# Two layers of bidirectional SSD, cross attention, differential attention and layer norm

A Trainium2 kernel in Tile, and a series of changes to it. Each change is traced through the code, then its result is given.

`build` first records a list of functions for both layers, and `emit` then runs that list in order while `ahead` loads each 4 KiB-per-partition weight unit into `wr` and splits it into `wh` and `wl` two units early. Each layer runs the state-space branch, cross attention, differential attention and the output projection with its norm. The branch pools `ssdp`, `crossp` and `diffp` open one after another over the same SBUF space, and the output stage works inside `diffp`. TensorE writes projections into the `pj` banks, other products into `pm`, and transposes and column sums into `pt`; ScalarE and VectorE read the banks out to SBUF, and the SP queue issues the DMAs. Order comes from recorded accesses to tiles: a reader waits for its writer, and a new tile waits until a slot of its tag, or its address in a reused pool, has been released by all accessors of the earlier tile.

## The inputs

The reference program's inputs, by name, type and shape:

~~~text
x: float32 [1, 512, 1024]
mem: float32 [1, 256, 1024]
positions: int32 [1, 512]
w_in: float32 [2, 1024, 14400]
conv_w: float32 [2, 5, 3072]
conv_b: float32 [2, 3072]
dt_bias: float32 [2, 2, 32]
a_log: float32 [2, 2, 32]
d_skip: float32 [2, 32]
ssd_norm_w: float32 [2, 2048]
diff_lam: float32 [2, 4, 64]
diff_norm_w: float32 [2, 128]
w_mem_kv: float32 [2, 1024, 2048]
w_br_ssd: float32 [2, 2048, 1024]
w_br_diff: float32 [2, 1024, 1024]
w_br_cross: float32 [2, 1024, 1024]
gate_b: float32 [2, 3, 1024]
w_out: float32 [2, 1024, 1024]
ln_g: float32 [2, 1024]
ln_b: float32 [2, 1024]
~~~

## The kernel

This version passes the check below.

~~~python
import math
from contextlib import ExitStack
import numpy as np
import concourse.bass as bass
import concourse.bacc as bacc
import concourse.tile as tile
from concourse import mybir
from concourse.bass_utils import run_bass_kernel_spmd
F32 = mybir.dt.float32
F32R = mybir.dt.float32r
I32 = mybir.dt.int32
AF = mybir.ActivationFunctionType
ALU = mybir.AluOpType
AX = mybir.AxisListType
PSUM = bass.MemoryType.PSUM
DRAM = bass.MemoryType.DRAM
P = 128
S = 512
D = 1024
KC = D // P
NL = 2
M = 256
EPS = 1e-5
ALPHA = (2 * NL) ** 0.25
NH = 32
UZ, UXS, UB, UC, UQ, UK, UV, UDG, UCQ, UCG, UGL = 0, 16, 32, 36, 40, 48, 56, 64, 72, 80, 88
UMK, UMV, UBS, UBD, UBC, UO, NU = 112, 120, 128, 144, 152, 160, 168
PCW, PCB, PNW, PGB, PDN, PLG, PLB, PDS, NP_ = 0, 120, 144, 160, 184, 185, 193, 201, 217
CID, CTF, CTB, CON, CMK, CINV, CSG, NCST = 0, 128, 256, 384, 512, 768, 769, 770
AHEAD = {(0, 1): [(2, 0)], (0, 2): [(2, 1)], (0, 3): [(2, 2)], (1, 1): [(2, 3)], (1, 3): [(2, 4)],
         (2, 1): [(1, 0)], (2, 3): [(1, 1)], (3, 1): [(1, 2)], (3, 3): [(1, 3)]}
def bc(ap, shape):
    return ap.broadcast_to(shape)
class Net:
    def __init__(self, ctx, tc, a, out):
        self.tc, self.nc, self.a, self.out = tc, tc.nc, a, out
        self.plan = []
        E = ctx.enter_context
        pool = tc.tile_pool
        self.cp = E(pool(name="cp", bufs=1))
        self.wp = E(pool(name="wp", bufs=2))
        self.xp = E(pool(name="xp", bufs=1))
        self.dp = E(pool(name="dp", bufs=2, space=DRAM))
        self.pj = E(pool(name="pj", bufs=3, space=PSUM))
        self.pm = E(pool(name="pm", bufs=3, space=PSUM))
        self.pt = E(pool(name="pt", bufs=2, space=PSUM))
        self.n = 0
    def t(self, pool, shape, tag, dt=F32, bufs=None):
        self.n += 1
        kw = {} if bufs is None else {"bufs": bufs}
        return pool.tile(shape, dt, tag=tag, name=f"{tag}_{self.n}", **kw)
    def bank(self, pool, tag):
        return self.t(pool, [P, 512], tag)
    def tt(self, out, a, b, op, eng=None):
        (eng or self.nc.vector).tensor_tensor(out=out, in0=a, in1=b, op=op)
    def stt(self, out, a, s, b, op0, op1):
        self.nc.vector.scalar_tensor_tensor(out=out, in0=a, scalar=s, in1=b, op0=op0, op1=op1)
    def ts(self, out, a, s1, op0, s2=None, op1=None, eng=None):
        kw = {} if op1 is None else {"op1": op1}
        (eng or self.nc.vector).tensor_scalar(out=out, in0=a, scalar1=s1, scalar2=s2, op0=op0, **kw)
    def act(self, out, a, f=AF.Copy, **kw):
        self.nc.scalar.activation(out=out, in_=a, func=f, **kw)
    def split(self, h, l, x):
        self.act(h, x)
        self.tt(l, x, h, ALU.subtract)
    def mm(self, out, a, b, first=True, last=True):
        self.nc.tensor.matmul(out=out, lhsT=a, rhs=b, start=first, stop=last)
    def mm3(self, out, ah, al, bh, bl, first, last):
        self.mm(out, al, bh, first, False)
        self.mm(out, ah, bl, False, False)
        self.mm(out, ah, bh, False, last)
    def tr(self, out, x):
        self.nc.tensor.transpose(out=out, in_=x, identity=self.ident)
    def rsqrt(self, pool, x, n):
        y = self.t(pool, [P, n], "rs_y")
        u = self.t(pool, [P, n], "rs_u")
        q = self.t(pool, [P, n], "rs_q")
        self.ts(q.bitcast(I32), x.bitcast(I32), 1, ALU.logical_shift_right)
        self.ts(y.bitcast(I32), q.bitcast(I32), -1.0, ALU.mult, float(0x5F3759DF), ALU.add)
        self.ts(u, x, -0.5, ALU.mult)
        for _ in range(3):
            self.tt(q, y, y, ALU.mult)
            self.tt(q, q, u, ALU.mult)
            self.stt(y, q, 1.5, y, ALU.add, ALU.mult)
        return y
    def T(self, fn, unit=None):
        self.plan.append((unit, fn))
    def emit(self, look_raw=2, look=2):
        units = [u for u, _ in self.plan if u is not None]
        raws, done, k = {}, {}, 0
        def ahead(upto_raw, upto):
            for i in range(len(raws), min(upto_raw, len(units))):
                r = self.t(self.wp, [P, 1024], "wr", bufs=2)
                self.nc.sync.dma_start(out=r, in_=self.a["wu"][units[i][0], units[i][1]])
                raws[i] = r
            for i in range(len(done), min(upto, len(units))):
                h = self.t(self.wp, [P, 1024], "wh", F32R, bufs=3)
                l = self.t(self.wp, [P, 1024], "wl", F32R, bufs=3)
                self.split(h, l, raws[i])
                done[i] = (h, l)
        ahead(1, 1)
        self.setup()
        for u, fn in self.plan:
            ahead(k + look_raw + (u is not None), k + look + (u is not None))
            if u is None:
                fn()
            else:
                fn(*done[k])
                k += 1
    def proj(self, wh, wl, rh=None, rl=None, n=512):
        rh, rl = (self.xh, self.xl) if rh is None else (rh, rl)
        ps = self.bank(self.pj, "pj")
        for k in range(KC):
            c = slice(k * P, (k + 1) * P)
            h, l = (rh[k], rl[k]) if isinstance(rh, list) else (rh[:, k, :], rl[:, k, :])
            self.mm3(ps[:, :n], wh[:, c], wl[:, c], h, l, k == 0, k == KC - 1)
        return ps[:, :n]
    def setup(self):
        nc, a = self.nc, self.a
        cst = self.t(self.cp, [P, NCST], "cst")
        self.ident = cst[:, CID:CID + P]
        self.tf = cst[:, CTF:CTF + P]
        self.tb = cst[:, CTB:CTB + P]
        self.ones = cst[:, CON:CON + P]
        self.msk = cst[:, CMK:CMK + 2 * P].rearrange("p (d q) -> p d q", d=2)
        self.xh = self.t(self.xp, [P, KC, S], "xh", F32R)
        self.xl = self.t(self.xp, [P, KC, S], "xl", F32R)
        with self.tc.tile_pool(name="s0", bufs=1, reuse_waits="tile") as sp:
            for k in range(KC):
                x0 = self.t(sp, [P, S], "x0", bufs=KC)
                nc.sync.dma_start(out=x0, in_=a["xT"][:, k, :])
                self.split(self.xh[:, k, :], self.xl[:, k, :], x0)
        nc.sync.dma_start(out=cst, in_=a["cst"])
        self.cst = cst
    def rope_tables(self, sp, tag):
        nc, cst = self.nc, self.cst
        MAGIC = 1.5 * 2.0 ** 23
        self.cos = self.t(self.cp, [P, S], "cos")
        self.sin = self.t(self.cp, [P, S], "sin")
        t0, t1 = (self.t(sp, [P, 4, S], tag) for _ in range(2))
        pi = t0[:, 0, :].bitcast(I32)
        nc.sync.dma_start(out=pi, in_=self.a["pos"].broadcast_to([P, S]))
        ang, m, m1 = (t0[:, i, :] for i in (1, 2, 3))
        r, k, tot = (t1[:, i, :] for i in (0, 1, 2))
        nc.vector.tensor_copy(out=ang, in_=pi)
        self.ts(ang, ang, cst[:, CINV:CINV + 1], ALU.mult)
        def bits(v, n):
            f, e = math.frexp(v)
            return math.ldexp(round(f * 2 ** n), e - n)
        tau = 2.0 * math.pi
        tau_lo = 2.4492935982947064e-16
        p1 = bits(tau, 12)
        p2 = bits(tau - p1, 12)
        p3 = tau - p1 - p2 + tau_lo
        def rnd(o, x, s):
            self.ts(o, x, s, ALU.mult, MAGIC, ALU.add)
            self.ts(o, o, MAGIC, ALU.subtract)
        def wrap(x):
            rnd(k, x, 1.0 / tau)
            for part in (p1, p2, p3):
                self.stt(x, k, -part, x, ALU.mult, ALU.add)
        rnd(m, ang, 1.0 / 4096.0)
        self.stt(tot, m, -4096.0, ang, ALU.mult, ALU.add)
        wrap(tot)
        rnd(m1, m, 1.0 / 1024.0)
        self.stt(m, m1, -1024.0, m, ALU.mult, ALU.add)
        for mult, e in ((m, 12), (m1, 22)):
            c = math.remainder(2.0 ** e, tau)
            c -= tau_lo * round((2.0 ** e - c) / tau)
            c1 = bits(c, 12)
            c2 = bits(c - c1, 12)
            c3 = c - c1 - c2
            self.ts(r, mult, c1, ALU.mult)
            wrap(r)
            for part in (c2, c3):
                self.stt(r, mult, part, r, ALU.mult, ALU.add)
            self.tt(tot, tot, r, ALU.add)
        wrap(tot)
        lim = 3.1415925
        self.ts(r, tot, 0.5, ALU.mult)
        self.ts(tot, tot, lim, ALU.min, -lim, ALU.max)
        self.act(self.sin, tot, AF.Sin)
        self.ts(self.sin, self.sin, cst[:, CSG:CSG + 1], ALU.mult)
        self.act(r, r, AF.Sin)
        self.tt(r, r, r, ALU.mult)
        self.ts(self.cos, r, -2.0, ALU.mult, 1.0, ALU.add)
    def layer_params(self, l):
        nc, a = self.nc, self.a
        pr = self.t(self.cp, [P, NP_], "pr", bufs=2)
        nc.sync.dma_start(out=pr, in_=a["pk"][l])
        self.par = pr
        self.hgb = self.t(self.cp, [P, 24], "hgb", bufs=2)
        self.ts(self.hgb, pr[:, PGB:PGB + 24], 0.5, ALU.mult)
        self.hcw = self.t(self.cp, [P, 144], "hcw", bufs=2)
        self.ts(self.hcw, pr[:, PCW:PCW + 144], 0.5, ALU.mult)
    def mem_kv(self, l):
        def load(mp, big="mhl", raw="m0", out="mo", tmp="mv"):
            self.mp = mp
            self.mtags = out, tmp
            m = self.t(mp, [P, 2, KC, M], big, F32R, bufs=1)
            self.mh, self.ml = m[:, 0], m[:, 1]
            for k in range(0, KC, 2):
                m0 = self.t(mp, [P, 2, M], raw, bufs=2)
                self.nc.sync.dma_start(out=m0, in_=self.a["memT"][:, k:k + 2, :])
                self.split(self.mh[:, k:k + 2, :], self.ml[:, k:k + 2, :], m0)
            self.dk = [self.t(self.dp, [KC, P, 2, M], f"dkv{i}") for i in range(2)]
        def job(i, j):
            def f(wh, wl):
                x = self.proj(wh, wl, self.mh, self.ml, M)
                if i:
                    v = self.t(self.mp, [P, M], self.mtags[1], bufs=2)
                    self.act(v, x)
                    x = self.bank(self.pt, "pt")[:, :M]
                    for k in range(2):
                        self.tr(x[:, k * P:(k + 1) * P], v[:, k * P:(k + 1) * P])
                o = self.t(self.mp, [P, 2, M], self.mtags[0], F32R, bufs=2)
                self.split(o[:, 0, :], o[:, 1, :], x)
                self.nc.sync.dma_start(out=self.dk[i][j], in_=o.bitcast(F32))
            return f, (l, (UMV if i else UMK) + j)
        return load, job
    def dt_tables(self, l):
        nc, a, sp = self.nc, self.a, self.xp
        scr = self.t(self.sp, [P, 4 * S], "yh")
        scw = self.t(self.sp, [P, 4 * S], "yl", F32R)
        at = [0]
        def take(n, c=None):
            o = scr[:, at[0]:at[0] + n]
            at[0] += n
            return o if c is None else o.rearrange("p (c h) -> p c h", c=c)
        w = take(KC * 64, KC)
        nc.sync.dma_start(out=w, in_=a["wdt"][l])
        wh = scw[:, :KC * 64].rearrange("p (k h) -> p k h", k=KC)
        wl = scw[:, KC * 64:2 * KC * 64].rearrange("p (k h) -> p k h", k=KC)
        self.split(wh, wl, w)
        al = take(64)
        nc.sync.dma_start(out=al, in_=a["alog"][l:l + 1].broadcast_to([P, 64]))
        db = take(64)
        nc.sync.dma_start(out=db, in_=a["dtb"][l:l + 1].broadcast_to([P, 64]))
        self.act(al, al, AF.Exp)
        N = 256
        ps = self.bank(self.pj, "pj")
        for k in range(KC):
            self.mm3(ps[:64], wh[:, k, :], wl[:, k, :], self.xh[:, k, :], self.xl[:, k, :], k == 0, k == KC - 1)
        xc = self.t(self.sp, [64, S], "acc", bufs=2)
        self.act(xc, ps[:64])
        pt = self.bank(self.pt, "pt")
        for c in range(4):
            self.nc.tensor.transpose(out=pt[:, c * 64:(c + 1) * 64], in_=xc[:, c * P:(c + 1) * P],
                                     identity=self.ident[:64, :64])
        x = take(256, 4)
        self.tt(x, pt[:, :N].rearrange("p (c h) -> p c h", c=4), bc(db[:, None, :], [P, 4, 64]), ALU.add)
        e = take(256, 4)
        z = take(256, 4)
        z2 = take(256, 4)
        self.act(e, x, AF.Abs)
        self.act(e, e, AF.Exp, scale=-1.0)
        self.ts(z, e, 2.0, ALU.add)
        nc.vector.reciprocal(out=z, in_=z)
        self.tt(z, z, e, ALU.mult)
        self.tt(z2, z, z, ALU.mult)
        self.ts(e, z2, 2.0 / 17.0, ALU.mult)
        for i in range(15, 1, -2):
            self.stt(e, e, 2.0 / i, z2, ALU.add, ALU.mult)
        self.stt(z, e, 2.0, z, ALU.add, ALU.mult)
        dt = self.dt = self.t(sp, [P, 4, 64], "dt")
        self.stt(dt, x, 0.0, z, ALU.max, ALU.add)
        da = take(256, 4)
        self.stt(da, dt, -1.0, bc(al[:, None, :], [P, 4, 64]), ALU.mult, ALU.mult)
        cum = self.cum = self.t(sp, [P, 4, 64], "cum")
        wst = self.wst = self.t(sp, [P, 4, 64], "wst")
        dtot = self.dtot = self.t(sp, [P, 4, 64], "dtot")
        pc = self.bank(self.pm, "pm")
        pv = pc.rearrange("p (d c h) -> p d c h", d=4, c=4)
        for d, tri in ((0, self.tf), (1, self.tb)):
            self.mm(pv[:, d], tri, da[:, :, d * 32:(d + 1) * 32])
            self.act(cum[:, :, d * 32:(d + 1) * 32], pv[:, d])
        for d in range(2):
            self.mm(pv[:, 2 + d], self.ones, da[:, :, d * 32:(d + 1) * 32])
            ds_ = slice(d * 32, (d + 1) * 32)
            self.tt(wst[:, :, ds_], pv[:, 2 + d], cum[:, :, ds_], ALU.subtract)
            self.act(dtot[:, :, ds_], pv[:, 2 + d], AF.Exp)
        self.act(wst, wst, AF.Exp)
        self.tt(wst, wst, dt, ALU.mult)
        bi = self.bias = self.t(sp, [P, 4, 64], "bias")
        self.ts(bi, dt, 1e-37, ALU.max)
        self.act(bi, bi, AF.Ln)
        self.tt(bi, bi, cum, ALU.subtract)
        pt = self.bank(self.pt, "pt")
        for c in range(4):
            self.tr(pt[:64, c * P:(c + 1) * P], cum[:, c, :])
        cT = self.t(self.sp, [64, 2, S], "eb", bufs=2)
        self.act(cT[:, 0, :], pt[:64, :])
        self.act(cT[:, 1, :], pt[:64, :], AF.Exp)
        self.dab = self.t(self.dp, [64, S], "dab")
        self.deb = self.t(self.dp, [64, S], "deb")
        nc.sync.dma_start(out=self.dab, in_=cT[:, 0, :])
        nc.sync.dma_start(out=self.deb, in_=cT[:, 1, :])
    def conv(self, ps, ci, out):
        sp = self.sp
        acc = self.t(sp, [P, S], "acc", bufs=2)
        th = self.t(sp, [P, S], "th", bufs=2)
        cw = lambda j: self.hcw[:, ci * 5 + j:ci * 5 + j + 1]
        self.act(acc, ps, AF.Identity, scale=cw(2), bias=self.hcw[:, 120 + ci:121 + ci])
        for j in (-2, -1, 1, 2):
            o, i = slice(max(0, -j), S - max(0, j)), slice(max(0, j), S - max(0, -j))
            self.stt(acc[:, o], ps[:, i], cw(2 + j), acc[:, o], ALU.mult, ALU.add)
        self.act(th, acc, AF.Tanh)
        self.stt(out, th, 1.0, acc, ALU.add, ALU.mult)
    def ssd(self, l):
        nc = self.nc
        def begin():
            self.layer_params(l)
            self.br = self.t(self.xp, [P, KC, S], "mrg")
            self.sp_ctx = ExitStack()
            sp = self.sp = self.sp_ctx.enter_context(self.tc.tile_pool(name="ssdp", bufs=1, reuse_waits="tile"))
            self.sqa = self.t(sp, [P, S], "sqa")
            nc.gpsimd.memset(self.sqa, 0.0)
        def bpart(g):
            def f(wh, wl):
                self.bC = self.t(self.sp, [P, S], "bC")
                self.conv(self.proj(wh, wl), 16 + g, self.bC)
                pt = self.bank(self.pt, "pt")
                for c in range(4):
                    self.tr(pt[:, c * P:(c + 1) * P], self.bC[:, c * P:(c + 1) * P])
                self.bT = self.t(self.sp, [P, S], "bT")
                self.act(self.bT, pt)
            return f
        def cpart(g):
            def f(wh, wl):
                self.cC = self.t(self.sp, [P, S], "cC", bufs=2)
                self.conv(self.proj(wh, wl), 20 + g, self.cC)
                pg = self.bank(self.pm, "pm")
                for c in range(4):
                    q = slice(c * P, (c + 1) * P)
                    self.mm(pg[:, q], self.bC[:, q], self.cC[:, q])
                self.gs = self.t(self.sp, [P, 4, P], "gs", bufs=2)
                self.act(self.gs, pg.rearrange("p (c q) -> p c q", c=4))
                self.xsT = self.t(self.sp, [P, 4, S], "xsT", bufs=2)
                self.xsC = {}
            return f
        def xpart(g, b):
            def f(wh, wl):
                xc = self.xsC[b] = self.t(self.sp, [P, S], f"xsC{b}")
                self.conv(self.proj(wh, wl), 4 * g + b, xc)
                pt = self.bank(self.pt, "pt")
                for c in range(4):
                    self.tr(pt[:, c * P:(c + 1) * P], xc[:, c * P:(c + 1) * P])
                self.act(self.xsT[:, :, b * P:(b + 1) * P], pt.rearrange("p (c e) -> p c e", c=4))
            return f
        def states(g):
            def f():
                sp = self.sp
                self.prev = {}
                for d, order in ((0, (0, 1, 2)), (1, (3, 2, 1))):
                    hs = slice(d * 32 + g * 8, d * 32 + g * 8 + 8)
                    old = None
                    for c in order:
                        xw = self.t(sp, [P, 8, 64], "xw", bufs=2)
                        self.tt(xw, self.xsT[:, c, :].rearrange("p (h e) -> p h e", h=8),
                                bc(self.wst[:, c, hs, None], [P, 8, 64]), ALU.mult)
                        ps = self.bank(self.pm, "pm")
                        self.mm(ps, self.bT[:, c * P:(c + 1) * P], xw)
                        pv = self.t(sp, [P, 8, 64], f"prev{d}{c}")
                        psv = ps.rearrange("p (h e) -> p h e", h=8)
                        if old is None:
                            self.act(pv, psv)
                        else:
                            self.tt(pv, old, bc(self.dtot[:, c, hs, None], [P, 8, 64]), ALU.mult)
                            self.tt(pv, pv, psv, ALU.add)
                        old = pv
                        self.prev[d, c + 1 if d == 0 else c - 1] = pv.rearrange("p h e -> p (h e)")
            return f
        def zpart(g, b):
            def f(wh, wl):
                ps = self.proj(wh, wl)
                th = self.t(self.sp, [P, S], "th", bufs=2)
                self.act(th, ps, AF.Tanh, scale=0.5)
                self.sz = self.t(self.sp, [P, S], "sz", bufs=2)
                self.stt(self.sz, th, 1.0, ps, ALU.add, ALU.mult)
            return f
        def ypart(g, b):
            def f():
                sp = self.sp
                if b == 0:
                    self.yh = self.t(sp, [P, 4, S], "yh", F32R)
                    self.yl = self.t(sp, [P, 4, S], "yl", F32R)
                eb = self.t(sp, [P, 2, S], "eb", bufs=2)
                for hh in range(2):
                    h = g * 8 + 2 * b + hh
                    src = self.deb.rearrange("(d h) q -> h d q", d=2)[h:h + 1]
                    nc.sync.dma_start(out=eb[hh * 64:(hh + 1) * 64], in_=src.broadcast_to([64, 2, S]))
                for d, cs in ((0, (1, 2, 3)), (1, (0, 1, 2))):
                    ps = self.bank(self.pm, "pm")
                    for c in cs:
                        q = slice(c * P, (c + 1) * P)
                        self.mm(ps[:, q], self.prev[d, c][:, b * P:(b + 1) * P], self.cC[:, q])
                    q = slice(cs[0] * P, (cs[2] + 1) * P)
                    self.tt(eb[:, d, q], ps[:, q], eb[:, d, q], ALU.mult)
                py = self.bank(self.pm, "pm")
                for hh in range(2):
                    h = g * 8 + 2 * b + hh
                    ab = self.t(sp, [P, 2, 4, P], "ab", bufs=2)
                    src = self.dab.rearrange("(d h) q -> h d q", d=2)[h:h + 1]
                    nc.sync.dma_start(out=ab.rearrange("p d c q -> p d (c q)"), in_=src.broadcast_to([P, 2, S]))
                    self.tt(ab, ab, bc(self.msk[:, :, None, :], [P, 2, 4, P]), ALU.min)
                    for d in range(2):
                        for c in range(4):
                            j = 32 * d + h
                            self.act(ab[:, d, c, :], ab[:, d, c, :], AF.Exp, bias=self.bias[:, c, j:j + 1])
                    self.tt(ab[:, 0], ab[:, 0], ab[:, 1], ALU.add)
                    m = self.t(sp, [P, 4, P], "m", bufs=2)
                    self.tt(m, ab[:, 0], self.gs, ALU.mult)
                    for c in range(4):
                        e = slice(b * P + hh * 64, b * P + hh * 64 + 64)
                        self.mm(py[hh * 64:(hh + 1) * 64, c * P:(c + 1) * P], self.xsT[:, c, e], m[:, c, :])
                y = self.t(sp, [P, S], "y", bufs=2)
                self.stt(y, self.xsC[b], self.par[:, PDS + 4 * g + b:PDS + 4 * g + b + 1], py, ALU.mult, ALU.add)
                self.tt(y[:, P:], y[:, P:], eb[:, 0, P:], ALU.add)
                self.tt(y[:, :3 * P], y[:, :3 * P], eb[:, 1, :3 * P], ALU.add)
                self.tt(y, y, self.sz, ALU.mult)
                nw = self.par[:, PNW + 4 * g + b:PNW + 4 * g + b + 1]
                self.act(self.yh[:, b, :], y, scale=nw)
                self.stt(self.yl[:, b, :], y, nw, self.yh[:, b, :], ALU.mult, ALU.subtract)
                sq = self.t(sp, [P, S], "sq", bufs=1)
                self.act(sq, y, AF.Square)
                self.tt(self.sqa, self.sqa, sq, ALU.add, nc.gpsimd)
            return f
        def wpart(g, u):
            def f(wh, wl):
                yh, yl = self.yhl[g]
                for i in range(2):
                    ps = self.bank(self.pj, "pj")
                    for k in range(4):
                        c = slice(k * 256 + i * P, k * 256 + (i + 1) * P)
                        self.mm3(ps, wh[:, c], wl[:, c], yh[:, k, :], yl[:, k, :], k == 0, k == 3)
                    o = self.br[:, 2 * u + i, :]
                    if g == 0:
                        self.act(o, ps)
                    else:
                        self.tt(o, o, ps, ALU.add)
            return f
        def keep(g):
            def f():
                self.yhl = {g: (self.yh, self.yl)}
            return f
        def norm():
            sp = self.sp
            pt = self.bank(self.pt, "pt")
            for c in range(4):
                self.mm(pt[:, c:c + 1], self.sqa[:, c * P:(c + 1) * P], self.ones[:, 0:1])
            ms = self.t(sp, [P, 4], "ms")
            self.ts(ms, pt[:, 0:4], 1.0 / 2048.0, ALU.mult, 4.0 * EPS, ALU.add)
            r = self.rsqrt(sp, ms, 4)
            pr = self.bank(self.pm, "pm")
            for c in range(4):
                self.mm(pr[:, c * P:(c + 1) * P], bc(r[:, c:c + 1], [P, P]), self.ident)
            self.rB = self.t(sp, [P, S], "acc", bufs=2)
            self.act(self.rB, pr)
        def gpart(j):
            def f(wh, wl):
                self.gt[j] = self.gate(self.sp, wh, wl, 0, j, "th" if j % 4 < 2 else "sz")
            return f
        def fin(j):
            def f():
                t, o = self.gt.pop(j), self.br[:, j, :]
                self.stt(t, t, 1.0, self.rB, ALU.add, ALU.mult)
                self.tt(o, o, t, ALU.mult)
            return f
        def close():
            self.mrg = self.br
            self.sp_ctx.close()
        ahead = AHEAD
        self.ahead_gates = {ij for v in ahead.values() for ij in v}
        self.dgt = {}
        self.T(begin)
        for g in range(4):
            jobs = [(bpart(g), (l, UB + g)), (cpart(g), (l, UC + g))]
            jobs += [(xpart(g, b), (l, UXS + 4 * g + b)) for b in range(4)]
            for i, (fn, u) in enumerate(jobs):
                self.T(fn, u)
                if g == 0 and i == 2:
                    self.T(lambda: self.dt_tables(l))
                if g and i > 1:
                    self.T(wpart(g - 1, i - 2), (l, UBS + 4 * (g - 1) + i - 2))
            self.T(states(g))
            for b in range(4):
                self.T(zpart(g, b), (l, UZ + 4 * g + b))
                self.T(ypart(g, b))
                for i, j in ahead.get((g, b), ()):
                    self.gate_ahead(l, i, j, lambda: self.sp, "tg")
            self.T(keep(g))
        self.gt = {}
        self.T(norm)
        for j in range(3):
            self.T(gpart(j), (l, UGL + j))
        for u in range(4):
            self.T(wpart(3, u), (l, UBS + 12 + u))
        for j in range(KC):
            if j + 3 < KC:
                self.T(gpart(j + 3), (l, UGL + j + 3))
            self.T(fin(j))
        self.T(close)
    def gate(self, pool, wh, wl, i, j, tag, bufs=2):
        ps = self.proj(wh, wl)
        t = self.t(pool, [P, S], tag, bufs=bufs)
        self.act(t, ps, AF.Tanh, scale=0.5, bias=self.hgb[:, 8 * i + j:8 * i + j + 1])
        return t
    def gate_ahead(self, l, i, j, pool, tag):
        def f(wh, wl):
            t = self.gate(pool(), wh, wl, i, j, tag)
            d = self.dgt[i, j] = self.t(self.dp, [P, S], f"dgt{i}{j}")
            self.nc.sync.dma_start(out=d, in_=t)
        self.T(f, (l, UGL + 8 * i + j))
    def branch_out(self, l, pool, i, ub, y, tags, after=None):
        st = {}
        def g(j):
            def f(wh, wl):
                st[j] = self.gate(pool(), wh, wl, i, j, tags[j // 2])
            return f
        def r(j):
            def f():
                st[j] = self.t(pool(), [P, S], tags[j // 2], bufs=2)
                self.nc.sync.dma_start(out=st[j], in_=self.dgt.pop((i, j)))
            return f
        def b(j):
            def f(wh, wl):
                yh, yl = y()
                ps = self.proj(wh, wl, yh, yl)
                t = st.pop(j)
                self.stt(t, t, 1.0, ps, ALU.add, ALU.mult)
                o = self.mrg[:, j, :]
                self.tt(o, o, t, ALU.add)
            return f
        for j in range(KC):
            if (i, j) in self.ahead_gates:
                self.T(r(j))
            else:
                self.T(g(j), (l, UGL + 8 * i + j))
        for j in range(KC):
            self.T(b(j), (l, ub + j))
            if after is not None:
                self.T(lambda j=j: after(j))
    def cross(self, l):
        nc = self.nc
        def begin():
            self.cp_ctx = ExitStack()
            cp = self.crp = self.cp_ctx.enter_context(self.tc.tile_pool(name="crossp", bufs=2, reuse_waits="tile"))
            if load is not None:
                load(cp, raw="cpp")
                self.rope_tables(cp, "cw")
            self.cy = [self.t(cp, [P, KC, S], f"cy{i}", F32R, bufs=1) for i in range(2)]
            self.mkv, self.cw = {}, {}
        def fetch(i, h):
            def f():
                t = self.mkv[i] = self.t(self.crp, [P, 2, 2, M], f"mkv{i}", F32R)
                nc.sync.dma_start(out=t.bitcast(F32), in_=self.dk[i][2 * h:2 * h + 2].rearrange("j p s m -> p j s m"))
            return f
        def qpart(h, i):
            def f(wh, wl):
                if i == 0:
                    self.cq = self.t(self.crp, [P, 2, 2, S], "cq", F32R)
                ps = self.proj(wh, wl)
                self.split(self.cq[:, 0, i, :], self.cq[:, 1, i, :], ps)
            return f
        def att(h):
            def f():
                cp = self.crp
                cq, mk = self.cq, self.mkv[0]
                cw = self.cw[h] = self.t(cp, [P, 2, 2, S], "cw", F32R)
                for qp in range(2):
                    ps = self.bank(self.pm, "pm")
                    for i in range(2):
                        q = slice((2 * qp + i) * P, (2 * qp + i + 1) * P)
                        for k in range(2):
                            self.mm3(ps[:, i * M:(i + 1) * M], cq[:, 0, k, q], cq[:, 1, k, q],
                                     mk[:, k, 0, :], mk[:, k, 1, :], k == 0, k == 1)
                    mx = self.t(cp, [P, 2], "cmx")
                    sm = self.t(cp, [P, 2], "csm")
                    psv = ps.rearrange("p (i m) -> p i m", i=2)
                    nc.vector.reduce_max(out=mx, in_=psv, axis=AX.X)
                    self.ts(mx, mx, -1.0 / 16.0, ALU.mult)
                    p = self.t(cp, [P, 2, M], "cpp")
                    for i in range(2):
                        self.act(p[:, i, :], psv[:, i, :], AF.Exp, scale=1.0 / 16.0, bias=mx[:, i:i + 1],
                                 accum_out=sm[:, i:i + 1])
                    nc.vector.reciprocal(out=sm, in_=sm)
                    for i in range(2):
                        self.ts(p[:, i, :], p[:, i, :], sm[:, i:i + 1], ALU.mult, 0.5, ALU.mult)
                    pt = self.bank(self.pt, "pt")
                    for k in range(2):
                        for i in range(2):
                            self.tr(pt[:, (2 * k + i) * P:(2 * k + i + 1) * P], p[:, i, k * P:(k + 1) * P])
                    q = slice(2 * qp * P, 2 * (qp + 1) * P)
                    self.split(cw[:, 0, :, q], cw[:, 1, :, q], pt.rearrange("p (k q) -> p k q", k=2))
            return f
        def opart(h, i):
            def f(wh, wl):
                cp, mv = self.crp, self.mkv[1]
                j = 2 * h + i
                ps = self.proj(wh, wl)
                th = self.t(cp, [P, S], "cth")
                self.act(th, ps, AF.Tanh, scale=0.5)
                self.stt(th, th, 1.0, ps, ALU.add, ALU.mult)
                po = self.bank(self.pm, "pm")
                for k in range(2):
                    e = slice(k * P, (k + 1) * P)
                    self.mm3(po, mv[:, i, 0, e], mv[:, i, 1, e], self.cw[h][:, 0, k, :], self.cw[h][:, 1, k, :],
                             k == 0, k == 1)
                self.tt(th, th, po, ALU.mult)
                self.split(self.cy[0][:, j, :], self.cy[1][:, j, :], th)
            return f
        load, job = self.mem_kv(l) if l == 0 else (None, None)
        def kv(i, h):
            if job is not None:
                for j in range(2):
                    self.T(*job(i, 2 * h + j))
            self.T(fetch(i, h))
        self.T(begin)
        for h in range(5):
            if h < 4:
                for i in range(2):
                    self.T(qpart(h, i), (l, UCQ + 2 * h + i))
                kv(0, h)
            if h:
                for i in range(2):
                    self.T(opart(h - 1, i), (l, UCG + 2 * (h - 1) + i))
            if h < 4:
                self.T(att(h))
                kv(1, h)
        self.branch_out(l, lambda: self.crp, 2, UBC, lambda: self.cy, ("cth", "cpp", "cq", "cw"))
        self.T(lambda: self.cp_ctx.close())
    def diff(self, l):
        nc = self.nc
        lam0 = 0.8 - 0.6 * math.exp(-0.3 * l)
        def begin():
            self.df_ctx = ExitStack()
            fp = self.fp = self.df_ctx.enter_context(self.tc.tile_pool(name="diffp", bufs=2, reuse_waits="tile"))
            self.dy = [self.t(fp, [P, KC, S], f"dy{i}", F32R, bufs=1) for i in range(2)]
            lq = self.t(fp, [P, 4, 64], "lq", bufs=1)
            nc.sync.dma_start(out=lq, in_=self.a["lam"][l:l + 1].broadcast_to([P, 4, 64]))
            lp = self.t(fp, [P, 2, 64], "lp", bufs=1)
            lv = lq.rearrange("p (i j) e -> p i j e", j=2)
            self.tt(lp, lv[:, :, 0, :], lv[:, :, 1, :], ALU.mult)
            ls = self.t(fp, [P, 2], "ls", bufs=1)
            nc.vector.reduce_sum(out=ls, in_=lp, axis=AX.X)
            self.act(ls, ls, AF.Exp)
            self.nlam = self.t(fp, [P, 1], "nlam", bufs=1)
            self.tt(self.nlam, ls[:, 1:2], ls[:, 0:1], ALU.subtract)
            self.ts(self.nlam, self.nlam, -lam0, ALU.add)
            self.dnw = self.t(fp, [P, 1], "dnw", bufs=1)
            self.ts(self.dnw, self.par[:, PDN:PDN + 1], 0.5 * (1.0 - lam0), ALU.mult)
            self.qk, self.v, self.sdg = {}, {}, {}
        def rope(h, nm):
            def f(wh, wl):
                fp = self.fp
                ps = self.proj(wh, wl)
                x = self.t(fp, [P, S], "rx")
                self.act(x, ps)
                sw = self.t(fp, [P, S], "rsw")
                for i in range(4):
                    nc.sync.dma_start(out=sw[32 * i:32 * i + 32], in_=x[32 * (i ^ 1):32 * (i ^ 1) + 32])
                o = self.t(fp, [P, S], "ro", bufs=1)
                self.tt(o, ps, self.cos, ALU.mult)
                self.tt(sw, sw, self.sin, ALU.mult)
                self.tt(o, o, sw, ALU.add)
                oh = self.t(fp, [P, S], "rt", F32R, bufs=3)
                ol = self.t(fp, [P, S], "rt", F32R, bufs=3) if nm == "q" else self.t(fp, [P, S], "rl", F32R)
                self.split(oh, ol, o)
                st = [self.t(fp, [P, S], f"st{nm}{c}", F32R) for c in range(2)]
                for c in range(2):
                    half = slice(64 * c, 64 * c + 64)
                    for i in range(2):
                        src = ol if nm == "q" and i != c else oh
                        nc.sync.dma_start(out=st[c][64 * i:64 * i + 64].bitcast(F32), in_=src[half].bitcast(F32))
                self.qk[h, nm] = (st, ol)
            return f
        def vpart(h):
            def f(wh, wl):
                fp = self.fp
                ps = self.proj(wh, wl)
                x = self.t(fp, [P, S], "rx")
                self.act(x, ps)
                pt = self.bank(self.pt, "pt")
                for c in range(4):
                    self.tr(pt[:, c * P:(c + 1) * P], x[:, c * P:(c + 1) * P])
                v = self.v[h] = [self.t(fp, [P, S], f"v{i}", F32R) for i in range(2)]
                self.split(v[0], v[1], pt)
            return f
        def gpart(h):
            def f(wh, wl):
                fp = self.fp
                ps = self.proj(wh, wl)
                th = self.t(fp, [P, S], "fth")
                self.act(th, ps, AF.Tanh, scale=0.5)
                g = self.sdg[h] = self.t(fp, [P, S], "sdg")
                self.stt(g, th, 1.0, ps, ALU.add, ALU.mult)
            return f
        def att(h):
            def f():
                fp = self.fp
                (q, _), (k, kl) = self.qk[h, "q"], self.qk[h, "k"]
                v, y = self.v[h], self.sdg[h]
                po = self.bank(self.pm, "pm")
                s0 = self.t(fp, [P, 4], "fs0")
                for qp in range(2):
                    wT = [self.t(fp, [P, 4, 2 * P], f"wT{i}", F32R) for i in range(2)]
                    for i in range(2):
                        qc = 2 * qp + i
                        qs = slice(qc * P, (qc + 1) * P)
                        mx = self.t(fp, [P, 2], "fmx")
                        sm = self.t(fp, [P, 2], "fsm")
                        pp = self.t(fp, [P, 2, S], "fpp")
                        for c in range(2):
                            ps = self.bank(self.pm, "pm")
                            half = slice(64 * c, 64 * c + 64)
                            self.mm(ps, q[c][:, qs], k[c], True, False)
                            self.mm(ps, q[c][half, qs], kl[half, :], False, True)
                            nc.vector.reduce_max(out=mx[:, c:c + 1], in_=ps, axis=AX.X)
                            self.ts(mx[:, c:c + 1], mx[:, c:c + 1], -0.125, ALU.mult)
                            self.act(pp[:, c, :], ps, AF.Exp, scale=0.125, bias=mx[:, c:c + 1],
                                     accum_out=s0[:, qc:qc + 1] if c == 0 else sm[:, 1:2])
                        nc.vector.reciprocal(out=sm[:, 1:2], in_=sm[:, 1:2])
                        self.ts(sm[:, 1:2], sm[:, 1:2], s0[:, qc:qc + 1], ALU.mult, self.nlam, ALU.mult)
                        self.stt(pp[:, 0, :], pp[:, 1, :], sm[:, 1:2], pp[:, 0, :], ALU.mult, ALU.add)
                        pt = self.bank(self.pt, "pt")
                        for kc in range(4):
                            self.tr(pt[:, kc * P:(kc + 1) * P], pp[:, 0, kc * P:(kc + 1) * P])
                        o = slice(i * P, (i + 1) * P)
                        self.split(wT[0][:, :, o], wT[1][:, :, o], pt.rearrange("p (k q) -> p k q", k=4))
                    for kc in range(4):
                        e = slice(kc * P, (kc + 1) * P)
                        self.mm3(po[:, 2 * qp * P:2 * (qp + 1) * P], v[0][:, e], v[1][:, e],
                                 wT[0][:, kc, :], wT[1][:, kc, :], kc == 0, kc == 3)
                sq = self.t(fp, [P, S], "fth")
                self.act(sq, po, AF.Square)
                self.stt(y, po, self.dnw, y, ALU.mult, ALU.mult)
                pt = self.bank(self.pt, "pt")
                for c in range(4):
                    self.mm(pt[:, c:c + 1], sq[:, c * P:(c + 1) * P], self.ones[:, 0:1])
                nc.vector.reciprocal(out=s0, in_=s0)
                ms = self.t(fp, [P, 4], "fms")
                self.stt(ms, pt[:, 0:4], 1.0 / 128.0, s0, ALU.mult, ALU.mult)
                self.tt(ms, ms, s0, ALU.mult)
                self.ts(ms, ms, EPS, ALU.add)
                r = self.rsqrt(fp, ms, 4)
                self.tt(r, r, s0, ALU.mult)
                pr = self.bank(self.pm, "pm")
                for c in range(4):
                    self.mm(pr[:, c * P:(c + 1) * P], bc(r[:, c:c + 1], [P, P]), self.ident)
                self.tt(y, y, pr, ALU.mult)
                self.split(self.dy[0][:, h, :], self.dy[1][:, h, :], y)
            return f
        self.T(begin)
        for h in range(9):
            if h < 8:
                self.T(rope(h, "q"), (l, UQ + h))
                self.T(rope(h, "k"), (l, UK + h))
            if h:
                self.T(att(h - 1))
            if h < 8:
                self.T(vpart(h), (l, UV + h))
                self.T(gpart(h), (l, UDG + h))
        mgs = ([], [])
        def merged(j):
            fp, self.mg = self.fp, mgs
            for i, (mg, tags) in enumerate(zip(mgs, (("wT0", "wT1"), ("fpp", "v0", "v1")))):
                if tags[0] == "fpp" and j >= 4:
                    mg.append(self.t(fp, [P, S], tags[1 + (j - 4) // 2], F32R))
                else:
                    if j % 2 == 0:
                        self.mgt[i] = self.t(fp, [P, 2, S], tags[j // 4], F32R)
                    mg.append(self.mgt[i][:, j % 2, :])
            self.split(mgs[0][j], mgs[1][j], self.mrg[:, j, :])
        self.mgt = [None, None]
        self.branch_out(l, lambda: self.fp, 1, UBD, lambda: self.dy, ("rx", "rsw", "stk0", "stk1"), merged)
    def wout(self, l, load):
        nc = self.nc
        last = l == NL - 1
        def begin():
            op = self.op = self.fp
            self.rT = self.t(op, [P, 4, D], "dy0", bufs=1)
            if last:
                gb = self.t(op, [P, 4, D], "dy1", bufs=1)
                self.gb = gb[:, 0, :], gb[:, 1, :]
                nc.sync.dma_start(out=gb[:, :2, :], in_=self.a["lngb"][l:l + 1].broadcast_to([P, 2, D]))
            else:
                load(op, "dy1", "rsw", "stq0", "fth")
        def part(j):
            def f(wh, wl):
                ps = self.proj(wh, wl, *self.mg)
                r = self.t(self.op, [P, S], "rx")
                self.ts(r, self.xl[:, j, :].bitcast(F32), ALPHA, ALU.mult)
                self.stt(r, self.xh[:, j, :].bitcast(F32), ALPHA, r, ALU.mult, ALU.add)
                self.stt(r, ps, 0.5, r, ALU.mult, ALU.add)
                pt = self.bank(self.pt, "pt")
                for c in range(4):
                    self.tr(pt[:, c * P:(c + 1) * P], r[:, c * P:(c + 1) * P])
                self.act(self.rT[:, :, j * P:(j + 1) * P], pt.rearrange("p (c e) -> p c e", c=4))
            return f
        def norm():
            op = self.op
            st = self.t(op, [P, 4, 4, 6], "bst", bufs=1)
            mv = self.t(op, [P, 4, 2], "bmv", bufs=1)
            ve = self.t(op, [P, 4], "bve", bufs=1)
            for c in range(4):
                for i in range(4):
                    nc.vector.bn_stats(out=st[:, c, i, :], in_=self.rT[:, c, i * 256:(i + 1) * 256])
                nc.vector.bn_aggr(out=mv[:, c, :], in_=st[:, c])
            self.ts(ve, mv[:, :, 1], EPS, ALU.add)
            r = self.rsqrt(op, ve, 4)
            self.stt(ve, mv[:, :, 0], -1.0, r, ALU.mult, ALU.mult)
            for c in range(4):
                if c % 2 or last:
                    self.act(self.rT[:, c, :], self.rT[:, c, :], AF.Identity, scale=r[:, c:c + 1], bias=ve[:, c:c + 1])
                else:
                    self.ts(self.rT[:, c, :], self.rT[:, c, :], r[:, c:c + 1], ALU.mult, ve[:, c:c + 1], ALU.add)
                if last:
                    self.tt(self.rT[:, c, :], self.rT[:, c, :], self.gb[0], ALU.mult)
                    self.tt(self.rT[:, c, :], self.rT[:, c, :], self.gb[1], ALU.add)
                    nc.sync.dma_start(out=self.out[c * P:(c + 1) * P, :], in_=self.rT[:, c, :])
            if not last:
                for j in range(KC):
                    pt = self.bank(self.pt, "pt")
                    for c in range(4):
                        self.tr(pt[:, c * P:(c + 1) * P], self.rT[:, c, j * P:(j + 1) * P])
                    x = self.t(op, [P, S], "rx")
                    g, b = self.par[:, PLG + j:PLG + j + 1], self.par[:, PLB + j:PLB + j + 1]
                    if j % 2:
                        self.act(x, pt, AF.Identity, scale=g, bias=b)
                    else:
                        self.ts(x, pt, g, ALU.mult, b, ALU.add)
                    self.split(self.xh[:, j, :], self.xl[:, j, :], x)
        return begin, [(part(j), (l, UO + j)) for j in range(KC)], norm, lambda: self.df_ctx.close()
    def build(self):
        for l in range(NL):
            self.ssd(l)
            self.cross(l)
            self.diff(l)
            load, job = self.mem_kv(l + 1) if l + 1 < NL else (None, None)
            begin, parts, norm, end = self.wout(l, load)
            self.T(begin)
            fill = []
            if job is not None:
                fill = [job(i, j) for i in range(2) for j in range(KC)]
            for fn, u in fill[:2] + parts:
                self.T(fn, u)
            self.T(norm)
            for fn, u in fill[2:]:
                self.T(fn, u)
            self.T(end)
        self.emit()
def pack(x, mem, positions, w_in, conv_w, conv_b, dt_bias, a_log, d_skip, ssd_norm_w, diff_lam, diff_norm_w,
         w_mem_kv, w_br_ssd, w_br_diff, w_br_cross, gate_b, w_out, ln_g, ln_b):
    A = np.ascontiguousarray
    def units(w):
        return w.reshape(KC, P, -1, P).transpose(2, 1, 0, 3).reshape(-1, P, 1024)
    wu = []
    for l in range(NL):
        bs = w_br_ssd[l].reshape(4, 4, P, 4, 256).transpose(0, 3, 2, 1, 4).reshape(16, P, 1024)
        wu.append(np.concatenate([
            units(np.concatenate([w_in[l][:, :5120], w_in[l][:, 5184:]], axis=1)),
            units(w_mem_kv[l]), bs, units(w_br_diff[l]), units(w_br_cross[l]), units(w_out[l])]))
    chan = lambda v: v.reshape(-1, P).T
    pk = []
    for l in range(NL):
        pk.append(np.concatenate([
            conv_w[l].reshape(5, 24, P).transpose(2, 1, 0).reshape(P, 120),
            chan(conv_b[l]), chan(ssd_norm_w[l]), chan(gate_b[l]), chan(diff_norm_w[l]),
            chan(ln_g[l]), chan(ln_b[l]), chan(np.repeat(d_skip[l], 64))], axis=1))
    ar = np.arange(P)
    inv = np.float32(1.0) / (10000.0 ** (np.arange(0, 64, 2) / 64)).astype(np.float32)
    cst = np.zeros((P, NCST), np.float32)
    cst[:, CID:CID + P] = np.eye(P)
    cst[:, CTF:CTF + P] = ar[:, None] <= ar[None, :]
    cst[:, CTB:CTB + P] = ar[:, None] >= ar[None, :]
    cst[:, CON:CON + P] = 1.0
    cst[:, CMK:CMK + P] = np.where(ar[:, None] <= ar[None, :], 0.0, -1e30)
    cst[:, CMK + P:CMK + 2 * P] = np.where(ar[:, None] >= ar[None, :], 0.0, -1e30)
    cst[:, CINV] = inv[ar % 32]
    cst[:, CSG] = np.where(ar % 64 < 32, -1.0, 1.0)
    return {
        "xT": A(x[0].T.reshape(KC, P, S).transpose(1, 0, 2)),
        "memT": A(mem[0].T.reshape(KC, P, M).transpose(1, 0, 2)),
        "pos": A(positions),
        "wu": A(np.stack(wu)),
        "wdt": A(w_in[:, :, 5120:5184].reshape(NL, KC, P, 64).transpose(0, 2, 1, 3)),
        "pk": A(np.stack(pk)),
        "alog": A(a_log.reshape(NL, 64)),
        "dtb": A(dt_bias.reshape(NL, 64)),
        "lam": A(diff_lam),
        "lngb": A(np.stack([ln_g, ln_b], axis=1)),
        "cst": cst,
    }
def kernel(**inputs):
    arrays = pack(**{k: np.asarray(v) for k, v in inputs.items()})
    nc = bacc.Bacc("TRN2", target_bir_lowering=False, num_devices=1)
    a = {k: nc.dram_tensor(k, v.shape, mybir.dt.from_np(v.dtype), kind="ExternalInput").ap()
         for k, v in arrays.items()}
    out = nc.dram_tensor("out", (S, D), F32, kind="ExternalOutput").ap()
    with tile.TileContext(nc) as tc:
        with ExitStack() as ctx:
            Net(ctx, tc, a, out).build()
    r = run_bass_kernel_spmd(nc, [arrays], core_ids=[0])
    return r.results[0]["out"].reshape(1, S, D)
~~~

## The check

Each version is built for the chip and then run in the instruction-level simulator with its race detector on. The run must end, and the outputs must be finite and agree with the reference within bounds. A version can fail by a data race (a PSUM bank conflict among them), a semaphore race, a deadlock, NaN or inf, wrong values, a read of memory that it has not written, or a refusal by the build. The simulator fills memory that was never written with NaN and refuses most reads of bytes that still belong to an earlier tile. Tile gives a tile its slot at its first write; tiles of one tag take their slots in the order in which the code first writes them, while other ready work may be reordered; a deadlock over slots is found when the kernel is built.

## Change 1, to the kernel above

~~~diff
--- before.py
+++ after.py
@@ -29,6 +29,7 @@
 CID, CTF, CTB, CON, CMK, CINV, CSG, NCST = 0, 128, 256, 384, 512, 768, 769, 770
 AHEAD = {(0, 1): [(2, 0)], (0, 2): [(2, 1)], (0, 3): [(2, 2)], (1, 1): [(2, 3)], (1, 3): [(2, 4)],
          (2, 1): [(1, 0)], (2, 3): [(1, 1)], (3, 1): [(1, 2)], (3, 3): [(1, 3)]}
+LT = LA = LN = LB = LD = LX = LS = 0
 def bc(ap, shape):
     return ap.broadcast_to(shape)
 class Net:
@@ -42,8 +43,8 @@
         self.xp = E(pool(name="xp", bufs=1))
         self.dp = E(pool(name="dp", bufs=2, space=DRAM))
         self.pj = E(pool(name="pj", bufs=3, space=PSUM))
-        self.pm = E(pool(name="pm", bufs=3, space=PSUM))
-        self.pt = E(pool(name="pt", bufs=2, space=PSUM))
+        self.pm = E(pool(name="pm", bufs=4, space=PSUM))
+        self.pt = E(pool(name="pt", bufs=1, space=PSUM))
         self.n = 0
     def t(self, pool, shape, tag, dt=F32, bufs=None):
         self.n += 1
@@ -63,6 +64,8 @@
     def split(self, h, l, x):
         self.act(h, x)
         self.tt(l, x, h, ALU.subtract)
+    def late(self, n):
+        return self.tc.high_priority(offset=-n)
     def mm(self, out, a, b, first=True, last=True):
         self.nc.tensor.matmul(out=out, lhsT=a, rhs=b, start=first, stop=last)
     def mm3(self, out, ah, al, bh, bl, first, last):
@@ -343,8 +346,9 @@
                 xc = self.xsC[b] = self.t(self.sp, [P, S], f"xsC{b}")
                 self.conv(self.proj(wh, wl), 4 * g + b, xc)
                 pt = self.bank(self.pt, "pt")
-                for c in range(4):
-                    self.tr(pt[:, c * P:(c + 1) * P], xc[:, c * P:(c + 1) * P])
+                with self.late(LX):
+                    for c in range(4):
+                        self.tr(pt[:, c * P:(c + 1) * P], xc[:, c * P:(c + 1) * P])
                 self.act(self.xsT[:, :, b * P:(b + 1) * P], pt.rearrange("p (c e) -> p c e", c=4))
             return f
         def states(g):
@@ -359,7 +363,8 @@
                         self.tt(xw, self.xsT[:, c, :].rearrange("p (h e) -> p h e", h=8),
                                 bc(self.wst[:, c, hs, None], [P, 8, 64]), ALU.mult)
                         ps = self.bank(self.pm, "pm")
-                        self.mm(ps, self.bT[:, c * P:(c + 1) * P], xw)
+                        with self.late(LS):
+                            self.mm(ps, self.bT[:, c * P:(c + 1) * P], xw)
                         pv = self.t(sp, [P, 8, 64], f"prev{d}{c}")
                         psv = ps.rearrange("p (h e) -> p h e", h=8)
                         if old is None:
@@ -410,9 +415,10 @@
                     self.tt(ab[:, 0], ab[:, 0], ab[:, 1], ALU.add)
                     m = self.t(sp, [P, 4, P], "m", bufs=2)
                     self.tt(m, ab[:, 0], self.gs, ALU.mult)
-                    for c in range(4):
-                        e = slice(b * P + hh * 64, b * P + hh * 64 + 64)
-                        self.mm(py[hh * 64:(hh + 1) * 64, c * P:(c + 1) * P], self.xsT[:, c, e], m[:, c, :])
+                    with self.late(LD):
+                        for c in range(4):
+                            e = slice(b * P + hh * 64, b * P + hh * 64 + 64)
+                            self.mm(py[hh * 64:(hh + 1) * 64, c * P:(c + 1) * P], self.xsT[:, c, e], m[:, c, :])
                 y = self.t(sp, [P, S], "y", bufs=2)
                 self.stt(y, self.xsC[b], self.par[:, PDS + 4 * g + b:PDS + 4 * g + b + 1], py, ALU.mult, ALU.add)
                 self.tt(y[:, P:], y[:, P:], eb[:, 0, P:], ALU.add)
@@ -723,20 +729,23 @@
                         self.ts(sm[:, 1:2], sm[:, 1:2], s0[:, qc:qc + 1], ALU.mult, self.nlam, ALU.mult)
                         self.stt(pp[:, 0, :], pp[:, 1, :], sm[:, 1:2], pp[:, 0, :], ALU.mult, ALU.add)
                         pt = self.bank(self.pt, "pt")
-                        for kc in range(4):
-                            self.tr(pt[:, kc * P:(kc + 1) * P], pp[:, 0, kc * P:(kc + 1) * P])
+                        with self.late(LT):
+                            for kc in range(4):
+                                self.tr(pt[:, kc * P:(kc + 1) * P], pp[:, 0, kc * P:(kc + 1) * P])
                         o = slice(i * P, (i + 1) * P)
                         self.split(wT[0][:, :, o], wT[1][:, :, o], pt.rearrange("p (k q) -> p k q", k=4))
-                    for kc in range(4):
-                        e = slice(kc * P, (kc + 1) * P)
-                        self.mm3(po[:, 2 * qp * P:2 * (qp + 1) * P], v[0][:, e], v[1][:, e],
-                                 wT[0][:, kc, :], wT[1][:, kc, :], kc == 0, kc == 3)
+                    with self.late(LA):
+                        for kc in range(4):
+                            e = slice(kc * P, (kc + 1) * P)
+                            self.mm3(po[:, 2 * qp * P:2 * (qp + 1) * P], v[0][:, e], v[1][:, e],
+                                     wT[0][:, kc, :], wT[1][:, kc, :], kc == 0, kc == 3)
                 sq = self.t(fp, [P, S], "fth")
                 self.act(sq, po, AF.Square)
                 self.stt(y, po, self.dnw, y, ALU.mult, ALU.mult)
                 pt = self.bank(self.pt, "pt")
-                for c in range(4):
-                    self.mm(pt[:, c:c + 1], sq[:, c * P:(c + 1) * P], self.ones[:, 0:1])
+                with self.late(LN):
+                    for c in range(4):
+                        self.mm(pt[:, c:c + 1], sq[:, c * P:(c + 1) * P], self.ones[:, 0:1])
                 nc.vector.reciprocal(out=s0, in_=s0)
                 ms = self.t(fp, [P, 4], "fms")
                 self.stt(ms, pt[:, 0:4], 1.0 / 128.0, s0, ALU.mult, ALU.mult)
@@ -745,8 +754,9 @@
                 r = self.rsqrt(fp, ms, 4)
                 self.tt(r, r, s0, ALU.mult)
                 pr = self.bank(self.pm, "pm")
-                for c in range(4):
-                    self.mm(pr[:, c * P:(c + 1) * P], bc(r[:, c:c + 1], [P, P]), self.ident)
+                with self.late(LB):
+                    for c in range(4):
+                        self.mm(pr[:, c * P:(c + 1) * P], bc(r[:, c:c + 1], [P, P]), self.ident)
                 self.tt(y, y, pr, ALU.mult)
                 self.split(self.dy[0][:, h, :], self.dy[1][:, h, :], y)
             return f
~~~

The change gives `pm` four PSUM banks and `pt` one, and wraps several transposes and matmuls in `late(n)`, which calls `tc.high_priority(offset=-n)` with every `n` set to 0. Two things are to be checked: whether every `pt` tile can be read and released without a later `pt` tile being written first, and whether each wrapped instruction still keeps its order against the reader of its tile.

`bank` allocates `[P, 512]` float32, 2 KiB or one bank, so `pj`, `pm` and `pt` take 3 + 4 + 1 = 8 banks, which is what the PSUM page of the Trainium skill gives. Every `pt` tile is written by transposes or one-column matmuls and then read out to SBUF before the code writes the next one: in the differential `att`, `split` empties each transposed tile into `wT`, and `self.stt(ms, pt[:, 0:4], ...)` empties the column sums. No such reader takes an operand from a later `pt` tile. The earliest unfinished instruction in code order therefore always finds the earlier `pt` tile fully read, and the single slot goes round. `pm` only gains a slot.

`late(0)` passes an offset of 0. Priority ranks instructions that are already ready, and readiness comes from tile accesses. `self.act(pv, psv)`, the `stt` reading `py`, `self.act(sq, po, AF.Square)` and `self.tt(y, y, pr, ALU.mult)` read what the wrapped blocks write, so each waits for its writer. First writes within a tag stay in code order.

Verdict: it passes the check.

Result: the version passed the check.

## Change 2, to the kernel above

~~~diff
--- before.py
+++ after.py
@@ -112,8 +112,7 @@
         ps = self.bank(self.pj, "pj")
         for k in range(KC):
             c = slice(k * P, (k + 1) * P)
-            h, l = (rh[k], rl[k]) if isinstance(rh, list) else (rh[:, k, :], rl[:, k, :])
-            self.mm3(ps[:, :n], wh[:, c], wl[:, c], h, l, k == 0, k == KC - 1)
+            self.mm3(ps[:, :n], wh[:, c], wl[:, c], rh[:, k, :], rl[:, k, :], k == 0, k == KC - 1)
         return ps[:, :n]
     def setup(self):
         nc, a = self.nc, self.a
@@ -194,13 +193,12 @@
         self.hcw = self.t(self.cp, [P, 144], "hcw", bufs=2)
         self.ts(self.hcw, pr[:, PCW:PCW + 144], 0.5, ALU.mult)
     def mem_kv(self, l):
-        def load(mp, big="mhl", raw="m0", out="mo", tmp="mv"):
+        def load(mp):
             self.mp = mp
-            self.mtags = out, tmp
-            m = self.t(mp, [P, 2, KC, M], big, F32R, bufs=1)
-            self.mh, self.ml = m[:, 0], m[:, 1]
+            self.mh = self.t(mp, [P, KC, M], "mh", F32R, bufs=1)
+            self.ml = self.t(mp, [P, KC, M], "ml", F32R, bufs=1)
             for k in range(0, KC, 2):
-                m0 = self.t(mp, [P, 2, M], raw, bufs=2)
+                m0 = self.t(mp, [P, 2, M], "m0", bufs=1)
                 self.nc.sync.dma_start(out=m0, in_=self.a["memT"][:, k:k + 2, :])
                 self.split(self.mh[:, k:k + 2, :], self.ml[:, k:k + 2, :], m0)
             self.dk = [self.t(self.dp, [KC, P, 2, M], f"dkv{i}") for i in range(2)]
@@ -208,12 +206,12 @@
             def f(wh, wl):
                 x = self.proj(wh, wl, self.mh, self.ml, M)
                 if i:
-                    v = self.t(self.mp, [P, M], self.mtags[1], bufs=2)
+                    v = self.t(self.mp, [P, M], "mv", bufs=2)
                     self.act(v, x)
                     x = self.bank(self.pt, "pt")[:, :M]
                     for k in range(2):
                         self.tr(x[:, k * P:(k + 1) * P], v[:, k * P:(k + 1) * P])
-                o = self.t(self.mp, [P, 2, M], self.mtags[0], F32R, bufs=2)
+                o = self.t(self.mp, [P, 2, M], "mo", F32R, bufs=2)
                 self.split(o[:, 0, :], o[:, 1, :], x)
                 self.nc.sync.dma_start(out=self.dk[i][j], in_=o.bitcast(F32))
             return f, (l, (UMV if i else UMK) + j)
@@ -511,7 +509,7 @@
             d = self.dgt[i, j] = self.t(self.dp, [P, S], f"dgt{i}{j}")
             self.nc.sync.dma_start(out=d, in_=t)
         self.T(f, (l, UGL + 8 * i + j))
-    def branch_out(self, l, pool, i, ub, y, tags, after=None):
+    def branch_out(self, l, pool, i, ub, y, tags):
         st = {}
         def g(j):
             def f(wh, wl):
@@ -538,15 +536,13 @@
                 self.T(g(j), (l, UGL + 8 * i + j))
         for j in range(KC):
             self.T(b(j), (l, ub + j))
-            if after is not None:
-                self.T(lambda j=j: after(j))
     def cross(self, l):
         nc = self.nc
         def begin():
             self.cp_ctx = ExitStack()
             cp = self.crp = self.cp_ctx.enter_context(self.tc.tile_pool(name="crossp", bufs=2, reuse_waits="tile"))
             if load is not None:
-                load(cp, raw="cpp")
+                load(cp)
                 self.rope_tables(cp, "cw")
             self.cy = [self.t(cp, [P, KC, S], f"cy{i}", F32R, bufs=1) for i in range(2)]
             self.mkv, self.cw = {}, {}
@@ -760,35 +756,30 @@
             if h < 8:
                 self.T(vpart(h), (l, UV + h))
                 self.T(gpart(h), (l, UDG + h))
-        mgs = ([], [])
-        def merged(j):
-            fp, self.mg = self.fp, mgs
-            for i, (mg, tags) in enumerate(zip(mgs, (("wT0", "wT1"), ("fpp", "v0", "v1")))):
-                if tags[0] == "fpp" and j >= 4:
-                    mg.append(self.t(fp, [P, S], tags[1 + (j - 4) // 2], F32R))
-                else:
-                    if j % 2 == 0:
-                        self.mgt[i] = self.t(fp, [P, 2, S], tags[j // 4], F32R)
-                    mg.append(self.mgt[i][:, j % 2, :])
-            self.split(mgs[0][j], mgs[1][j], self.mrg[:, j, :])
-        self.mgt = [None, None]
-        self.branch_out(l, lambda: self.fp, 1, UBD, lambda: self.dy, ("rx", "rsw", "stk0", "stk1"), merged)
+        self.branch_out(l, lambda: self.fp, 1, UBD, lambda: self.dy, ("rx", "rsw", "stk0", "stk1"))
+        self.T(lambda: self.df_ctx.close())
     def wout(self, l, load):
         nc = self.nc
         last = l == NL - 1
         def begin():
-            op = self.op = self.fp
-            self.rT = self.t(op, [P, 4, D], "dy0", bufs=1)
+            self.op_ctx = ExitStack()
+            op = self.op = self.op_ctx.enter_context(self.tc.tile_pool(name="outp", bufs=2, reuse_waits="tile"))
+            self.rT = self.t(op, [P, 4, D], "rT", bufs=1)
             if last:
-                gb = self.t(op, [P, 4, D], "dy1", bufs=1)
-                self.gb = gb[:, 0, :], gb[:, 1, :]
-                nc.sync.dma_start(out=gb[:, :2, :], in_=self.a["lngb"][l:l + 1].broadcast_to([P, 2, D]))
+                self.gb = [self.t(op, [P, D], "gb", bufs=4) for _ in range(2)]
+                for i in range(2):
+                    nc.sync.dma_start(out=self.gb[i], in_=self.a["lngb"][l, i:i + 1].broadcast_to([P, D]))
             else:
-                load(op, "dy1", "rsw", "stq0", "fth")
+                load(op)
+            mh = self.t(op, [P, KC, S], "mgh", F32R, bufs=1)
+            ml = self.t(op, [P, KC, S], "mgl", F32R, bufs=1)
+            self.mg = (mh, ml)
+            for j in range(KC):
+                self.split(mh[:, j, :], ml[:, j, :], self.mrg[:, j, :])
         def part(j):
             def f(wh, wl):
                 ps = self.proj(wh, wl, *self.mg)
-                r = self.t(self.op, [P, S], "rx")
+                r = self.t(self.op, [P, S], "rC")
                 self.ts(r, self.xl[:, j, :].bitcast(F32), ALPHA, ALU.mult)
                 self.stt(r, self.xh[:, j, :].bitcast(F32), ALPHA, r, ALU.mult, ALU.add)
                 self.stt(r, ps, 0.5, r, ALU.mult, ALU.add)
@@ -823,14 +814,14 @@
                     pt = self.bank(self.pt, "pt")
                     for c in range(4):
                         self.tr(pt[:, c * P:(c + 1) * P], self.rT[:, c, j * P:(j + 1) * P])
-                    x = self.t(op, [P, S], "rx")
+                    x = self.t(op, [P, S], "rC")
                     g, b = self.par[:, PLG + j:PLG + j + 1], self.par[:, PLB + j:PLB + j + 1]
                     if j % 2:
                         self.act(x, pt, AF.Identity, scale=g, bias=b)
                     else:
                         self.ts(x, pt, g, ALU.mult, b, ALU.add)
                     self.split(self.xh[:, j, :], self.xl[:, j, :], x)
-        return begin, [(part(j), (l, UO + j)) for j in range(KC)], norm, lambda: self.df_ctx.close()
+        return begin, [(part(j), (l, UO + j)) for j in range(KC)], norm, lambda: self.op_ctx.close()
     def build(self):
         for l in range(NL):
             self.ssd(l)
~~~

The change gives `mem_kv` and `wout` tags of their own, closes `diffp` before opening a new pool `outp`, and splits `mrg` into two whole tiles in `begin`. Two things are to be checked: whether `crossp` and `outp` fit in SBUF beside the pools open with them, and whether `outp` tiles are written only after the `diffp` tiles at those addresses have been released.

In layer 0 `crossp` holds `mh` and `ml` (8 KiB each), `m0` 2, `mv` 2, `mo` 4, `cw` 16, `cq` 16, `cy0` and `cy1` 32, `mkv0` and `mkv1` 16, `cpp` 4 and `cth` 4: 112 KiB, plus about 0.1 for `cmx` and `csm`. `cp`, `wp` and `xp` take about 10.1, 32 and 53. Of the ≈208 KiB that the SBUF page of the Trainium skill calls usable, about 112.9 remain, so `crossp` fits. With `bufs=1`, each `m0` is read by its `split` before the next DMA overwrites it. `outp` needs about 77 KiB in layer 0 and 69 in layer 1.

`self.T(lambda: self.df_ctx.close())` is planned after all eight `b(j)`, the last readers of `dy`, and `wout` allocates every SBUF tile from `self.op`. No access to a `diffp` tile follows the close, so each one's release depends only on earlier code. `reuse_waits="tile"` makes each `outp` tile wait for the tiles at its address. The merge reads `mrg`, which lies in `xp`, and `proj` indexes `mgh` and `mgl` as whole tiles.

Verdict: it passes the check.

Result: the version passed the check.

## Change 3, on top of change 2

~~~diff
--- before.py
+++ after.py
@@ -355,7 +355,7 @@
                     for c in order:
                         xw = self.t(sp, [P, 8, 64], "xw", bufs=2)
                         self.tt(xw, self.xsT[:, c, :].rearrange("p (h e) -> p h e", h=8),
-                                bc(self.wst[:, c, hs, None], [P, 8, 64]), ALU.mult)
+                                bc(self.wst[:, c, hs, None], [P, 8, 64]), ALU.mult, nc.gpsimd)
                         ps = self.bank(self.pm, "pm")
                         self.mm(ps, self.bT[:, c * P:(c + 1) * P], xw)
                         pv = self.t(sp, [P, 8, 64], f"prev{d}{c}")
@@ -485,7 +485,7 @@
                 self.T(zpart(g, b), (l, UZ + 4 * g + b))
                 self.T(ypart(g, b))
                 for i, j in ahead.get((g, b), ()):
-                    self.gate_ahead(l, i, j, lambda: self.sp, "tg")
+                    self.gate_ahead(l, i, j, lambda: self.sp, "th")
             self.T(keep(g))
         self.gt = {}
         self.T(norm)
~~~

The change moves the `xw` multiply in `states` to `nc.gpsimd` and puts the tiles of `gate_ahead` under the tag `th` instead of `tg`. Two things are to be checked: whether every operand of the `xw` multiply lies in memory that GpSimd can access, and whether the two `th` slots are released in time for all users of that tag, in the order the code writes them.

The output `xw` is a tile of `ssdp`, `self.xsT` is another, and `self.wst` comes from `self.xp`; all three are SBUF. The PSUM tile `ps` is touched only by the matmul that follows and by the ScalarE or VectorE instruction that forms `pv`. GpSimd, which has no PSUM access, meets none here. `tt` already takes an engine as its fifth argument, and each core multiplies its own partitions.

The tag `th` has two slots of 2 KiB, and every user makes a `[P, S]` tile. `conv` and `zpart` read theirs in the `stt` right after the tanh. `gate_ahead` reads its tile once, in `self.nc.sync.dma_start(out=d, in_=t)`, before the next planned function writes another.

In the closing part `gpart(0)` and `gpart(1)` take both slots. `fin(0)` comes before `gpart(4)`, and `fin(1)` before `gpart(5)`, so each new write follows the last reader of the tile two places back. At most two `th` tiles are live in code order, and the earliest unfinished instruction always gets its slot.

Verdict: it passes the check.

Result: the version passed the check.

## Change 4, to the kernel above

~~~diff
--- before.py
+++ after.py
@@ -760,17 +760,17 @@
             if h < 8:
                 self.T(vpart(h), (l, UV + h))
                 self.T(gpart(h), (l, UDG + h))
-        mgs = ([], [])
+        self.mg = ([], [])
         def merged(j):
-            fp, self.mg = self.fp, mgs
-            for i, (mg, tags) in enumerate(zip(mgs, (("wT0", "wT1"), ("fpp", "v0", "v1")))):
+            fp = self.fp
+            for i, (mg, tags) in enumerate(zip(self.mg, (("wT0", "wT1"), ("fpp", "v0", "v1")))):
                 if tags[0] == "fpp" and j >= 4:
                     mg.append(self.t(fp, [P, S], tags[1 + (j - 4) // 2], F32R))
                 else:
                     if j % 2 == 0:
                         self.mgt[i] = self.t(fp, [P, 2, S], tags[j // 4], F32R)
                     mg.append(self.mgt[i][:, j % 2, :])
-            self.split(mgs[0][j], mgs[1][j], self.mrg[:, j, :])
+            self.split(self.mg[0][j], self.mg[1][j], self.mrg[:, j, :])
         self.mgt = [None, None]
         self.branch_out(l, lambda: self.fp, 1, UBD, lambda: self.dy, ("rx", "rsw", "stk0", "stk1"), merged)
     def wout(self, l, load):
~~~

The change drops the local `mgs`, assigns `self.mg` in the body of `diff`, and has `merged` append to and split into `self.mg`. Two things are to be checked: whether `merged(j)` splits `mrg` into the tiles that it has just appended for its own layer, and whether `proj`, called from `part` in `wout`, reads that same layer's live tiles through `self.mg`.

`build` calls `diff(0)` and `diff(1)` before `emit` runs any planned function, so both assignments `self.mg = ([], [])` come first and only the second pair of lists remains. In layer 0 `merged` fills entries 0 to 7. In layer 1 its appends make entries 8 to 15, but `self.split(self.mg[0][j], self.mg[1][j], ...)` still indexes 0 to 7, which are layer 0's tiles.

`proj` in layer 1 also reads `rh[k]` for 0 to 7. A tile is released after its last accessor, so layer 0's pairs of `wT0`, `wT1`, `fpp`, `v0` and `v1` tiles, 8 + 8 + 8 + 4 + 4 = 32 KiB, stay held until layer 1's output projection.

`cp`, `wp` and `xp` leave about 113 KiB. Layer 1's `ssdp`, over the closed `diffp`, needs 112, so some of its tiles wait for those 32 KiB. Their release needs layer 1's `mrg`, which needs `ssdp`. The projections behind cannot all run, because the three `pj` banks are first written in code order and each of the first group's is freed only after its reader writes an `ssdp` tile: three units keep all three `wh` slots, the next `split` waits for one, two unsplit units keep both `wr` slots, and the next weight DMA waits. The circle is closed.

Verdict: it deadlocks.

Result: the version deadlocked.

~~~text
DeadlockException: Deadlock detected!
Tile wh_1943_10745 (needed by I-10747, InstActivation from kernel.py::62) is waiting for a slot of tag 'wh' of pool 'wp' (bufs=3); all of that tag's slots are held by wh_1902_10511, wh_1912_10560, wh_1935_10698.
Tile wr_1976_10877 (needed by I-10878, InstDMACopy from kernel.py::94) is waiting for a slot of tag 'wr' of pool 'wp' (bufs=2); all of that tag's slots are held by wr_1942_10743, wr_1950_10790.
If the tiles on a line above must be live at the same time, raise bufs= for their tag or give some of them another tag.
  line 900, in kernel: with tile.TileContext(nc) as tc:
~~~
